# A change to a kernel

A Trainium2 kernel in Tile for eight cores. Each change is traced through the code before it is run; then its result is given, and at the end why.

## The inputs

From the reference program:

~~~python
D_MODEL = 1024
BATCH = 1
SEQ = 1024
DEPTH = 2
CONV_WIDTH_MIX = D_MODEL // 2
CONV_GROUPS = 8
CONV_K = 3
DIFF_HEADS = 4
DIFF_HEAD_DIM = 64
DIFF_WIDTH = DIFF_HEADS * 2 * DIFF_HEAD_DIM
IN_WIDTH = 3 * CONV_WIDTH_MIX + 3 * DIFF_WIDTH
SPLITS = [CONV_WIDTH_MIX, 2 * CONV_WIDTH_MIX, 3 * CONV_WIDTH_MIX,
          3 * CONV_WIDTH_MIX + DIFF_WIDTH, 3 * CONV_WIDTH_MIX + 2 * DIFF_WIDTH]
Q_BLOCK = 128
ROPE_THETA = 10000.0
SUBLN_EPS = 1e-5
RWKV_HEAD = 64
RWKV_HEADS = D_MODEL // RWKV_HEAD
LORA_DECAY = 64
LORA_AAA = 64
LORA_MV = 32
LORA_GATE = 160
GN_EPS = 64e-5
D_FF = 2816
FFN_CONV_K = 3
DN_ALPHA = (2 * DEPTH) ** 0.25
DN_BETA = (8 * DEPTH) ** -0.25
LN_EPS = 1e-5
N_EVEN = (DEPTH + 1) // 2
N_ODD = DEPTH // 2
kernel_name = 'hybrid_shortconv_diffattn_rwkv7_deepnorm'
~~~

The reference program's inputs, by name, type and shape, before any split over the cores:

~~~text
x: bfloat16 [1, 1024, 1024]
ev_w_in: bfloat16 [1, 1024, 3072]
ev_conv_w: bfloat16 [1, 3, 512]
ev_lam_q1: bfloat16 [1, 64]
ev_lam_k1: bfloat16 [1, 64]
ev_lam_q2: bfloat16 [1, 64]
ev_lam_k2: bfloat16 [1, 64]
ev_subln_g: bfloat16 [1, 128]
ev_w_out: bfloat16 [1, 1024, 1024]
rw_mix: bfloat16 [1, 6, 1024]
rw_w_r: bfloat16 [1, 1024, 1024]
rw_w_k: bfloat16 [1, 1024, 1024]
rw_w_v: bfloat16 [1, 1024, 1024]
rw_w_o: bfloat16 [1, 1024, 1024]
rw_w0: bfloat16 [1, 1024]
rw_w1: bfloat16 [1, 1024, 64]
rw_w2: bfloat16 [1, 64, 1024]
rw_a0: bfloat16 [1, 1024]
rw_a1: bfloat16 [1, 1024, 64]
rw_a2: bfloat16 [1, 64, 1024]
rw_g1: bfloat16 [1, 1024, 160]
rw_g2: bfloat16 [1, 160, 1024]
rw_k_k: bfloat16 [1, 1024]
rw_k_a: bfloat16 [1, 1024]
rw_r_k: bfloat16 [1, 16, 64]
rw_gn_g: bfloat16 [1, 1024]
rw_gn_b: bfloat16 [1, 1024]
rw_v0: bfloat16 [0, 1024]
rw_v1: bfloat16 [0, 1024, 32]
rw_v2: bfloat16 [0, 32, 1024]
ffn_w_up: bfloat16 [2, 1024, 5632]
ffn_conv_w: bfloat16 [2, 3, 5632]
ffn_conv_b: bfloat16 [2, 5632]
ffn_w_down: bfloat16 [2, 2816, 1024]
ln1_g: bfloat16 [2, 1024]
ln1_b: bfloat16 [2, 1024]
ln2_g: bfloat16 [2, 1024]
ln2_b: bfloat16 [2, 1024]
~~~

## The kernel

This version passes the check below. Parts that the changes do not touch are left out, as marked.

~~~python
import numpy as np
import ml_dtypes
from concourse import mybir
import concourse.bass as bass
BF = mybir.dt.bfloat16
F32 = mybir.dt.float32
AF = mybir.ActivationFunctionType
OP = mybir.AluOpType
AX = mybir.AxisListType
ALPHA = 4.0 ** 0.25
G8 = [list(range(8))]
T0 = 8
# ... lines 13 to 20 left out
def _const_table():
    i = np.arange(128)
    cols = {}
# ... lines 24 to 52 left out
def _rope():
    inv = 1.0 / (10000.0 ** (np.arange(0, 64, 2, dtype=np.float32) / 64.0))
# ... lines 55 to 61 left out
    k.tc, k.nc, k.ins, k.outs = tc, nc, ins, outs
# ... lines 63 to 65 left out
def bank(k, pool, dt=F32, tag="b"):
    return pool.tile([128, 512 if dt == F32 else 1024], dt, name="bk_" + tag, tag=tag)
def alltoall(k, dst, src, stream):
    tc = k.tc
    with tc.collective(replica_groups=G8, shared_outs=[dst], sems=1, stream=stream) as cc:
        (r,) = cc.sems
        inc = cc.remote_dma_broadcast_einops(dst, src, remote_sem=r, rearrange="R p S f -> S p R f")
        cc.wait_inc(r, inc, acquire=[dst])
def allgather_xT(k, xT, xTl, stream):
    tc = k.tc
    dst = xT[:, :, T0:T0 + 1024].rearrange("p k (r t) -> p k r t", r=8)
    with tc.collective(replica_groups=G8, shared_outs=[dst], sems=1, stream=stream) as cc:
        (r,) = cc.sems
        inc = cc.remote_dma_broadcast_einops(dst, xTl, remote_sem=r, repeat="R p k t -> S p k R t")
# ... lines 80 to 82 left out
def body(k):
    tc, nc, ins, cp, wp = k.tc, k.nc, k.ins, k.cp, k.wp
# ... lines 85 to 101 left out
    k.half = cp.tile([128, 1], F32, name="half")
# ... lines 103 to 109 left out
    ffn(k, 1, k.xT, final=True)
    with tc.sbuf_pool(name="fin", bufs=1) as fp:
        fin = fp.tile([128, 8, 1024], BF, name="fin")
        with tc.collective(replica_groups=G8, shared_outs=[fin[:]], sems=1, stream="fin") as cc:
            (r,) = cc.sems
            inc = cc.remote_dma_broadcast_einops(fin[:], k.xres[:], remote_sem=r, repeat="R p f -> S p R f")
            cc.wait_inc(r, inc, acquire=[fin[:]])
        nc.sync.dma_start(out=k.outs[0][0].rearrange("(r p) d -> p r d", p=128), in_=fin[:])
def load_common(k, lp, pid):
    nc, ins, cp, wp, tc = k.nc, k.ins, k.cp, k.wp, k.tc
# ... lines 120 to 133 left out
def prep_common(k):
# ... lines 135 to 142 left out
        nc.tensor.transpose(pp[0:CW[j], j * 16:j * 16 + 16], k.prow[:, j * 128:j * 128 + CW[j]], k.c["ident"][0:16, 0:16])
    nc.tensor.transpose(pp[:, 64:72], k.vrow[:], k.c["ident"][0:8, 0:8])
# ... lines 145 to 151 left out
    k.b20 = cp.tile([128, 1], F32, name="b20")
    nc.vector.memset(k.b20[:], 0.5 * 20 * float(np.log(2.0)))
def load_wup(k, l):
    nc, ins, wp, pid = k.nc, k.ins, k.wp, k.pid
# ... lines 156 to 159 left out
def load_wdn(k, l, pool, xT):
    nc, ins = k.nc, k.ins
# ... lines 162 to 176 left out
def layer0_mixer(k, lp, pid):
    tc, nc, ins, cp, wp = k.tc, k.nc, k.ins, k.cp, k.wp
    ident = k.c["ident"]
    xtok = []
    for i in range(4):
        t = lp.tile([128, 2, 1024], BF, name=f"xtok{i}", tag="t4k", bufs=4)
        nc.sync.dma_start(out=t[:], in_=ins["x"][0, i * 256:(i + 1) * 256, :].rearrange("(a p) d -> p a d", p=128))
        xtok += [t[:, 0, :], t[:, 1, :]]
    w = lp.tile([128, 8, 448], BF, name="w_in")
    wi = ins["ev_w_in"][0].rearrange("(p k) c -> p k c", k=8)
# ... lines 187 to 193 left out
    nc.sync.dma_start(out=cwr[:], in_=ins["ev_conv_w"][0][:, bass.ds(pid * 64, 64)])
    lamv = lp.tile([128, 4, 64], BF, name="lamv")
    for i, n in enumerate(("ev_lam_q1", "ev_lam_k1", "ev_lam_q2", "ev_lam_k2")):
        nc.sync.dma_start(out=lamv[:, i, :], in_=ins[n][0:1, :].broadcast_to([128, 64]))
    subg16 = lp.tile([128, 1], BF, name="subg16")
    nc.sync.dma_start(out=subg16[:], in_=ins["ev_subln_g"][0].rearrange("(p o) -> p o", o=1))
# ... lines 200 to 204 left out
    nc.vector.tensor_scalar(out=subg[:], in0=subg16[:], scalar1=0.8, scalar2=None, op0=OP.mult)
# ... lines 206 to 209 left out
    nc.vector.tensor_reduce(out=lsum[:], in_=lpr[:], axis=AX.X, op=OP.add)
    lexp = lp.tile([128, 2], F32, name="lexp")
    nc.scalar.activation(out=lexp[:], in_=lsum[:], func=AF.Exp)
    nlam = lp.tile([128, 1], F32, name="nlam")
    nc.vector.scalar_tensor_tensor(out=nlam[:], in0=lexp[:, 1:2], scalar=-0.2, in1=lexp[:, 0:1], op0=OP.add, op1=OP.subtract)
    xT = new_xT(k, "xTx")
    with tc.psum_pool(name="psA", bufs=3) as pA, tc.psum_pool(name="psB", bufs=3) as pB:
        for i in range(8):
            p = bank(k, pB, BF)
            for kk in range(8):
                nc.tensor.transpose(p[:, kk * 128:(kk + 1) * 128], xtok[i][:, kk::8], ident)
            src = p[:].rearrange("p (k t) -> p k t", k=8)
            for q in range(2):
                dst = xT[q][:, :, T0 + i * 128:T0 + (i + 1) * 128]
                if i % 2:
                    nc.scalar.copy(out=dst, in_=src[:, 4 * q:4 * q + 4])
                else:
                    nc.vector.tensor_copy(out=dst, in_=src[:, 4 * q:4 * q + 4])
        cwp = bank(k, k.ps1, BF)
        nc.tensor.transpose(cwp[0:64, 0:3], cwr[:], ident[0:3, 0:3])
        cwc = lp.tile([64, 3], F32, name="cwc")
        nc.vector.tensor_copy(out=cwc[:], in_=cwp[0:64, 0:3])
        def proj(ps, c0, m, h):
            for kk in range(8):
                nc.tensor.matmul(ps[0:m, :], lhsT=w[:, kk, c0:c0 + m],
                                 rhs=xT[kk // 4][:, kk % 4, T0 + h * 512:T0 + h * 512 + 512], start=kk == 0, stop=kk == 7)
        qk = lp.tile([128, 1024], BF, name="qk")
        t1 = lp.tile([128, 1024], F32, name="t1", tag="t4k", bufs=4)
        t2 = lp.tile([128, 1024], F32, name="t2", tag="t4k", bufs=4)
        qT = lp.tile([64, 1024], BF, name="qT")
        kT = lp.tile([64, 1024], BF, name="kT")
        for h in range(2):
            s = slice(h * 512, h * 512 + 512)
            p = bank(k, pA)
            proj(p, 192, 128, h)
            nc.scalar.copy(out=qk[:, s], in_=p[:])
            nc.vector.tensor_mul(out=t1[:, s], in0=p[:], in1=rope[:, 0, s])
            p2 = bank(k, pA)
            nc.tensor.matmul(p2[:], lhsT=k.c["perm"], rhs=qk[:, s], start=True, stop=True)
            nc.vector.tensor_mul(out=t2[:, s], in0=p2[:], in1=rope[:, 1, s])
# ... lines 250 to 252 left out
        for g in range(2):
            p = bank(k, pB)
            for i in range(4):
                for kk in range(8):
                    nc.tensor.matmul(p[:, i * 128:(i + 1) * 128],
                                     lhsT=xT[kk // 4][:, kk % 4, T0 + (g * 4 + i) * 128:T0 + (g * 4 + i + 1) * 128],
                                     rhs=w[:, kk, 320:448], start=kk == 0, stop=kk == 7)
            nc.scalar.copy(out=V[:, g * 4:g * 4 + 4, :].rearrange("p a b -> p (a b)"), in_=p[:])
# ... lines 261 to 263 left out
        for h in range(2):
            s = slice(h * 512, h * 512 + 512)
            p = bank(k, pA)
            proj(p, 0, 128, h)
            nc.scalar.copy(out=gb[:, s], in_=p[0:64, :])
            nc.scalar.copy(out=gc[:, s], in_=p[64:128, :])
            p = bank(k, pA)
            proj(p, 128, 64, h)
# ... lines 272 to 275 left out
        nc.vector.tensor_scalar(out=c1[:], in0=u[:], scalar1=cwc[:, 2:3], scalar2=None, op0=OP.mult)
        nc.vector.scalar_tensor_tensor(out=c1[:, 1:], in0=u[:, :1023], scalar=cwc[:, 1:2], in1=c1[:, 1:], op0=OP.mult, op1=OP.add)
        nc.vector.scalar_tensor_tensor(out=c1[:, 2:], in0=u[:, :1022], scalar=cwc[:, 0:1], in1=c1[:, 2:], op0=OP.mult, op1=OP.add)
        nc.vector.tensor_mul(out=yaf, in0=c1[:], in1=gb[:])
        ya_r = lp.tile([64, 8, 128], BF, name="ya_r")
        alltoall(k, ya_r[:], ya[:], "c0")
    osend = lp.tile([128, 8, 128], F32, name="osend")
    o_r = lp.tile([128, 8, 128], F32, name="o_r")
    with tc.psum_pool(name="psS", bufs=2) as pS, tc.psum_pool(name="psT", bufs=2) as pT, tc.sbuf_pool(name="att", bufs=2) as at:
        for i in range(8):
            n = (i + 1) * 128
            S = pS.tile([128, 1024], F32, name="S")
            for c0 in range(0, n, 512):
                c1_ = min(c0 + 512, n)
                last = c1_ == n
                nc.tensor.matmul(S[:, c0:c1_], lhsT=qT[:, i * 128:(i + 1) * 128], rhs=kT[:, c0:c1_], start=True, stop=not last)
                if last:
                    nc.tensor.matmul(S[:, n - 128:n], lhsT=ident, rhs=k.c["causal"], start=False, stop=True)
            nm = at.tile([128, 1], F32, name="nm")
            nc.vector.tensor_reduce(out=nm[:], in_=S[:, 0:n], axis=AX.X, op=OP.max)
            nc.vector.tensor_scalar(out=nm[:], in0=nm[:], scalar1=-0.125, scalar2=None, op0=OP.mult)
            P = lp.tile([128, 1024], BF, name="P", tag="P", bufs=3)
            rs = at.tile([128, 1], F32, name="rs")
            nc.scalar.activation(out=P[:, 0:n], in_=S[:, 0:n], func=AF.Exp, bias=nm[:], scale=0.125, accum_out=rs[:])
            tp = bank(k, pT, BF)
            for j in range(i + 1):
                nc.tensor.transpose(tp[:, j * 128:(j + 1) * 128], P[:, j * 128:(j + 1) * 128], ident)
            PT = lp.tile([128, 1024], BF, name="PT", tag="PT", bufs=3)
            nc.vector.tensor_copy(out=PT[:, 0:n], in_=tp[:, 0:n])
            rr = at.tile([128, 1], F32, name="rr")
            nc.vector.reciprocal(out=rr[:], in_=rs[:])
            po = bank(k, k.ps1)
            for j in range(i + 1):
                nc.tensor.matmul(po[:, 0:128], lhsT=PT[:, j * 128:(j + 1) * 128], rhs=V[:, j, :], start=j == 0, stop=j == i)
            nc.scalar.activation(out=osend[:, i, :], in_=po[:, 0:128], func=AF.Copy, scale=rr[:])
        alltoall(k, o_r[:], osend[:], "a0")
        prep_common(k)
    with tc.psum_pool(name="psO", bufs=1) as pO, tc.psum_pool(name="psX", bufs=1) as pX:
        y = [pO.tile([128, 512], F32, name=f"y{h}") for h in range(2)]
# ... lines 315 to 318 left out
        nc.vector.scalar_tensor_tensor(out=oc[:], in0=o_r[:, 1::2, :], scalar=nlam[:], in1=o_r[:, 0::2, :], op0=OP.mult, op1=OP.add)
# ... lines 320 to 322 left out
        nc.vector.tensor_reduce(out=ss[:], in_=osq[:], axis=AX.X, op=OP.add)
        nc.vector.tensor_scalar(out=ss[:], in0=ss[:], scalar1=1.0 / 128, scalar2=1e-5, op0=OP.mult, op1=OP.add)
        rstd = lp.tile([128, 4], F32, name="orstd")
        nc.gpsimd.tensor_tensor(out=rstd[:], in0=ss[:], in1=k.half[:].broadcast_to([128, 4]), op=OP.pow)
        ob = lp.tile([128, 4, 128], BF, name="ob")
        nc.vector.tensor_mul(out=ob[:], in0=oc[:], in1=rstd[:].unsqueeze(2).broadcast_to([128, 4, 128]))
        tp = bank(k, k.ps1, BF)
        for h in range(4):
            nc.tensor.transpose(tp[:, h * 128:(h + 1) * 128], ob[:, h, :], ident)
        yb = lp.tile([128, 4, 128], BF, name="yb")
        nc.vector.tensor_scalar(out=yb[:].rearrange("p a b -> p (a b)"), in0=tp[:, 0:512], scalar1=subg[:], scalar2=None, op0=OP.mult)
# ... lines 334 to 336 left out
        layer_norm(k, y, 0, pX)
def layer_norm(k, y, s, pX, final=False):
    tc, nc = k.tc, k.nc
    lngb = k.lngb[s]
    z = k.ap.tile([128, 1024], F32, name="z", tag="z")
    st = k.ap.tile([128, 2, 6], F32, name="st", tag="st")
    mv = k.ap.tile([128, 2], F32, name="mv", tag="mv")
    for h in range(2):
        sl = slice(h * 512, h * 512 + 512)
        nc.vector.scalar_tensor_tensor(out=z[:, sl], in0=k.xres[:, sl], scalar=ALPHA, in1=y[h][:], op0=OP.mult, op1=OP.add)
        nc.vector.bn_stats(out=st[:, h, :], in_=z[:, sl])
    nc.vector.bn_aggr(out=mv[:], in_=st[:].rearrange("p a b -> p (a b)"))
    rs = k.ap.tile([128, 1], F32, name="lnrs", tag="lnrs")
    nc.vector.tensor_scalar(out=rs[:], in0=mv[:, 1:2], scalar1=1e-5, scalar2=None, op0=OP.add)
    nc.gpsimd.tensor_tensor(out=rs[:], in0=rs[:], in1=k.half[:], op=OP.pow)
    if not final:
        nmr = k.ap.tile([128, 1], F32, name="nmr", tag="nmr")
        nc.vector.tensor_scalar(out=nmr[:], in0=mv[:, 0:1], scalar1=rs[:], scalar2=-1.0, op0=OP.mult, op1=OP.mult)
        zv = z[:].rearrange("p (a k) -> p k a", k=8)
        xn = [k.ap.tile([128, 4, 128], BF, name=f"xn{q}", tag=f"xn{q}") for q in range(2)]
        nc.vector.tensor_scalar(out=xn[0][:], in0=zv[:, 0:4], scalar1=mv[:, 0:1], scalar2=rs[:], op0=OP.subtract, op1=OP.mult)
        nc.scalar.activation(out=xn[1][:], in_=zv[:, 4:8], func=AF.Identity, bias=nmr[:], scale=rs[:])
        xT = new_xT(k, f"xT{s + 1}_")
        xTl = [k.ap.tile([128, 4, 128], BF, name=f"xTl{q}", tag=f"xTl{q}") for q in range(2)]
        for q in range(2):
            for e in range(2):
                tp = bank(k, pX, BF, tag=f"t{q}{e}")
                for i in range(2):
                    nc.tensor.transpose(tp[:, i * 128:(i + 1) * 128], xn[q][:, 2 * e + i, :], k.c["ident"])
                for i in range(2):
                    src = tp[:, i * 128:(i + 1) * 128]
                    kk = 4 * q + 2 * e + i
                    g, b = k.lngT[:, s % 2, s // 2, kk:kk + 1], k.lnbT[:, s % 2, s // 2, kk:kk + 1]
                    if e:
                        nc.scalar.activation(out=xTl[q][:, 2 * e + i, :], in_=src, func=AF.Identity, bias=b, scale=g)
                    else:
                        nc.vector.tensor_scalar(out=xTl[q][:, 2 * e + i, :], in0=src, scalar1=g, scalar2=b, op0=OP.mult, op1=OP.add)
            allgather_xT(k, xT[q], xTl[q][:], f"x{s}{q}")
        k.xT, k.xTl = xT, xTl
    xr = k.ap.tile([128, 1024], BF, name=f"xres{s + 1}", tag="xres", bufs=2)
    if final:
        nc.vector.scalar_tensor_tensor(out=z[:], in0=z[:], scalar=mv[:, 0:1], in1=lngb[:, 0, :], op0=OP.subtract, op1=OP.mult)
        nc.vector.scalar_tensor_tensor(out=xr[:], in0=z[:], scalar=rs[:], in1=lngb[:, 1, :], op0=OP.mult, op1=OP.add)
    else:
        nc.vector.scalar_tensor_tensor(out=z[:], in0=z[:], scalar=mv[:, 0:1], in1=lngb[:, 0, :], op0=OP.subtract, op1=OP.mult)
        nc.vector.scalar_tensor_tensor(out=xr[:], in0=z[:], scalar=rs[:], in1=lngb[:, 1, :], op0=OP.mult, op1=OP.add)
    k.xres = xr
def ffn(k, l, xT, final=False):
    tc, nc = k.tc, k.nc
    acts = []
    with tc.sbuf_pool(name=f"wd{l}", bufs=1) as wd, tc.sbuf_pool(name=f"ffn{l}", bufs=2) as fp:
      wdn = load_wdn(k, l, wd, xT)
      with tc.psum_pool(name=f"psF{l}", bufs=3) as pF:
        hps = {}
        def up(j, g, q):
            if q == 0:
                hps[j, g] = pF.tile([128, 1024], F32, name="hp")
            for h in range(2):
                for kk in range(4):
                    nc.tensor.matmul(hps[j, g][0:CW[j], h * 512:h * 512 + 512], lhsT=k.wup[:, 4 * q + kk, g, j * 128:j * 128 + CW[j]],
                                     rhs=xT[q][:, kk, T0 + h * 512:T0 + h * 512 + 512], start=q == 0 and kk == 0, stop=q == 1 and kk == 3)
        for jg in ((0, 0), (0, 1), (1, 0)):
            up(*jg, 0)
        for j in range(3):
            cw = CW[j]
            branch = []
            for g in range(2):
# ... lines 404 to 411 left out
                for h in range(2):
                    s = slice(h * 512, h * 512 + 512)
                    nc.scalar.activation(out=acc[0:cw, s], in_=p[0:cw, s], func=AF.Identity, bias=w(3), scale=w(2))
                    a = max(h * 512, 1)
                    e = h * 512 + 512
                    nc.vector.scalar_tensor_tensor(out=acc[0:cw, a:e], in0=p[0:cw, a - 1:e - 1], scalar=w(1), in1=acc[0:cw, a:e], op0=OP.mult, op1=OP.add)
                    if h == 0:
                        nc.vector.tensor_copy(out=res[0:cw, 0:2], in_=acc[0:cw, 0:2])
                    a = max(h * 512, 2)
                    nc.vector.scalar_tensor_tensor(out=res[0:cw, a:e], in0=p[0:cw, a - 2:e - 2], scalar=w(0), in1=acc[0:cw, a:e], op0=OP.mult, op1=OP.add)
                branch.append(res)
            act = fp.tile([128, 8, 128], BF, name="act", tag="actj", bufs=3)
            af = act[:].rearrange("p a b -> p (a b)")
            for h in range(2):
                s = slice(h * 512, h * 512 + 512)
                sl = fp.tile([128, 512], BF, name="sl", tag="sl")
                nc.scalar.activation(out=sl[0:cw, :], in_=branch[0][0:cw, s], func=AF.Silu)
                nc.vector.tensor_mul(out=af[0:cw, s], in0=sl[0:cw, :], in1=branch[1][0:cw, s])
            ar = fp.tile([128, 8, 128], BF, name="ar", tag="arj", bufs=3)
            alltoall(k, ar[0:cw], act[0:cw], f"f{l}{j}")
            acts.append(ar)
      if l == 0:
          k.wo1 = k.wp.tile([128, 8, 1024], BF, name="wo1", tag="wo")
          nc.sync.dma_start(out=k.wo1[:], in_=k.ins["rw_w_o"][0].rearrange("(r p) c -> p r c", p=128))
          load_wup(k, 1)
          k.lngb += [load_lngb(k, 2)]
      else:
          k.lngb += [load_lngb(k, 3)]
      y = [bank(k, k.ps1) for h in range(2)]
      for j in range(3):
          for r in range(8):
              for h in range(2):
                  nc.tensor.matmul(y[h][:], lhsT=acts[j][0:CW[j], r, :], rhs=wdn[j][0:CW[j], r, h * 512:h * 512 + 512],
                                   start=j == 0 and r == 0, stop=j == 2 and r == 7)
      with_ps(k, y, l, final)
def with_ps(k, y, l, final):
    tc = k.tc
    with tc.psum_pool(name=f"psL{l}", bufs=1) as pX:
        layer_norm(k, y, l * 2 + 1, pX, final)
def load_l1(k):
    nc, ins, cp, wp = k.nc, k.ins, k.cp, k.wp
    mixT = cp.tile([128, 6, 8], BF, name="mixT")
    nc.sync.dma_start(out=mixT[:], in_=ins["rw_mix"][0].rearrange("i (p k) -> p i k", k=8))
    k.rkv = []
    for n, m in (("rw_w_r", 0), ("rw_w_k", 2), ("rw_w_v", 3)):
        wa = wp.tile([128, 8, 128], BF, name=n + "a")
        wb = wp.tile([128, 8, 128], BF, name=n + "b")
        nc.sync.dma_start(out=wa[:], in_=ins[n][0].rearrange("(p k) c -> p k c", k=8))
        nc.gpsimd.tensor_mul(out=wb[:], in0=wa[:], in1=mixT[:, m, :].unsqueeze(2).broadcast_to([128, 8, 128]))
        nc.gpsimd.tensor_sub(out=wa[:], in0=wa[:], in1=wb[:])
        k.rkv.append((wa, wb))
    la = wp.tile([128, 8, 288], BF, name="lora_a")
    lb = wp.tile([128, 8, 288], BF, name="lora_b")
    for n, m, o, wd in (("rw_w1", 1, 0, 64), ("rw_a1", 4, 64, 64), ("rw_g1", 5, 128, 160)):
        nc.sync.dma_start(out=la[:, :, o:o + wd], in_=ins[n][0].rearrange("(p k) c -> p k c", k=8))
        nc.gpsimd.tensor_mul(out=lb[:, :, o:o + wd], in0=la[:, :, o:o + wd], in1=mixT[:, m, :].unsqueeze(2).broadcast_to([128, 8, wd]))
    nc.gpsimd.tensor_sub(out=la[:], in0=la[:], in1=lb[:])
    k.la, k.lb = la, lb
    k.wa2 = wp.tile([128, 128], BF, name="wa2")
    nc.sync.dma_start(out=k.wa2[0:64, :], in_=ins["rw_w2"][0])
    nc.sync.dma_start(out=k.wa2[64:128, :], in_=ins["rw_a2"][0])
    k.g2 = wp.tile([128, 2, 128], BF, name="g2w")
    nc.sync.dma_start(out=k.g2[:, 0, :], in_=ins["rw_g2"][0, 0:128])
    nc.sync.dma_start(out=k.g2[0:32, 1, :], in_=ins["rw_g2"][0, 128:160])
    k.vrow = cp.tile([8, 128], BF, name="vrow")
    nc.vector.memset(k.vrow[:], 0.0)
    for i, n in enumerate(("rw_w0", "rw_a0", "rw_k_k", "rw_k_a", "rw_gn_g", "rw_gn_b")):
        nc.sync.dma_start(out=k.vrow[i:i + 1, :], in_=ins[n][0:1, :])
    nc.sync.dma_start(out=k.vrow[6:7, :], in_=ins["rw_r_k"][0].rearrange("h n -> (h n)").unsqueeze(0))
def lora_local(k, lp):
    tc, nc = k.tc, k.nc
    ls4 = lp.tile([128, 4, 128], BF, name="ls4")
    ls2 = lp.tile([32, 2, 128], BF, name="ls2")
    with tc.psum_pool(name="psLo", bufs=1) as pL:
        p4 = pL.tile([128, 512], F32, name="p4")
        p2 = pL.tile([128, 512], F32, name="p2")
        for i, w in enumerate((k.la, k.lb)):
            for c in range(3):
                m = 128 if c < 2 else 32
                o = p4[:, (2 * i + c) * 128:(2 * i + c + 1) * 128] if c < 2 else p2[0:32, i * 128:(i + 1) * 128]
                for kk in range(8):
                    nc.tensor.matmul(o, lhsT=w[:, kk, c * 128:c * 128 + m], rhs=k.xTl[kk // 4][:, kk % 4, :], start=kk == 0, stop=kk == 7)
        nc.scalar.copy(out=ls4[:].rearrange("p a b -> p (a b)"), in_=p4[:])
        nc.scalar.copy(out=ls2[:].rearrange("p a b -> p (a b)"), in_=p2[0:32, 0:256])
    k.lr4 = lp.tile([128, 4, T0 + 1024], BF, name="lr4")
    k.lr2 = lp.tile([32, 2, T0 + 1024], BF, name="lr2")
    nc.gpsimd.memset(k.lr4[:, :, 0:T0], 0.0)
    nc.gpsimd.memset(k.lr2[:, :, 0:T0], 0.0)
# ... lines 500 to 617 stand in the diff
            def turn(x, out, neg=False):
                p = pW.tile([128, CG, 64], BF, name="pt", tag="b")
                for j in range(CG):
                    for h in HS:
                        nc.tensor.transpose(p[h, j, :], x[h, cols(j)], c["ident"][h, h])
                if neg:
# ... lines 624 to 721 stand in the diff
~~~

## The check

Each version is built for the chip and then run in the instruction-level simulator with its race detector on. The run must end, and the outputs must be finite and agree with the reference within bounds. A version can fail by a data race, a semaphore race, a deadlock, NaN or inf, wrong values, a read of memory that it has not written, or a refusal by the build. The simulator fills memory that was never written with NaN and refuses most reads of bytes that still belong to an earlier tile. Tile gives a tile its slot at its first write; tiles of one tag take their slots in the order in which the code first writes them, while other ready work may be reordered; a deadlock over slots is found when the kernel is built. The race detector takes semaphore waits and drains, with what follows from them, as order. Queue order serves between TensorE's matmuls and transposes, except in the row-tile case below; on another engine it does not order a compute instruction's write after an earlier compute instruction's read, whatever the distance. It also counts as data races, when nothing orders them, two engines on one PSUM bank and 32-partition quadrant, reads included; two matmuls from different row tiles of one tiling mode into one bank and quadrant; and two Pool instructions in which different Q7 cores both read or both write the same 16 partitions, the cores being counted from each operand's start partition. A wait on an engine's compute instruction covers its earlier compute instructions. Most reads of SBUF or PSUM bytes last written under another tensor's name are refused, padding included.

## Change 1, to the kernel above

~~~diff
--- before.py
+++ after.py
@@ -500,118 +500,133 @@
     allgather_xT(k, k.lr4, ls4[:], "lo4")
     allgather_xT(k, k.lr2, ls2[:], "lo2")
 def layer1_mixer(k, lp):
-    tc, nc, ins = k.tc, k.nc, k.ins
-    ident, v_ = k.c["ident"], k.v
+    tc, nc = k.tc, k.nc
+    v_ = k.v
     lora_local(k, lp)
     xT = k.xT
     for q in range(2):
         nc.vector.memset(xT[q][:, :, 0:T0], 0.0)
-    T = lambda n, dt=BF, w=1024, tag=None: lp.tile([128, w], dt, name=n, tag=tag or n)
-    r, k0, v = T("r"), T("k0"), T("v")
-    kkn, sq = T("kkn"), T("sq")
-    sig, cs = T("sig", F32), T("cs", F32)
-    a, g = T("a"), T("g")
-    hwa, hg = T("hwa"), T("hg")
-    hg2 = lp.tile([32, 1024], BF, name="hg2")
     C0 = float(np.exp(-0.5))
-    P, Pi, Pp = T("P"), T("Pi"), T("Pp")
-    inv, ssm = T("inv"), T("ssm", F32)
-    PC = lp.tile([128, 16], F32, name="PC")
-    wo1 = k.wo1
-    with tc.psum_pool(name="psP", bufs=6) as pP:
+    HS = (slice(0, 64), slice(64, 128))
+    SL = (slice(0, 512), slice(512, 1024))
+    CG = 8
+    c = k.c
+    full = lambda n, dt=BF: lp.tile([128, 1024], dt, name=n)
+    half = lambda n, dt=BF, tag=None, bufs=2: lp.tile([128, 512], dt, name=n, tag=tag or n, bufs=bufs)
+    zs = lp.tile([128, 8, 128], BF, name="zs")
+    zr = lp.tile([128, 8, 128], BF, name="zr")
+    zsf = zs[:].rearrange("p a b -> p (a b)")
+    brk = lp.tile([128, 128], BF, name="brk")
+    nc.vector.tensor_scalar(out=brk[:], in0=c["bones"], scalar1=v_["rk"], scalar2=None, op0=OP.mult)
+    st = {}
+    with tc.psum_pool(name="psW", bufs=4) as pW, tc.psum_pool(name="psPo", bufs=2) as pPo:
+        def proj_part(p, w, h, q):
+            for i in range(2):
+                for kk in range(4):
+                    nc.tensor.matmul(p[:], lhsT=w[i][:, 4 * q + kk, :], rhs=xT[q][:, kk, T0 - i + h * 512:T0 - i + h * 512 + 512],
+                                     start=q == 0 and i == 0 and kk == 0, stop=q == 1 and i == 1 and kk == 3)
+        def evac_k(p, h):
+            kkn, k0, sq = half("kkn"), half("k0"), half("sq")
+            ssm = half("ssm", F32)
+            nc.scalar.activation(out=sq[:], in_=p[:], func=AF.Square, scale=v_["kk"])
+            nc.vector.tensor_copy(out=k0[:], in_=p[:])
+            nc.scalar.activation(out=kkn[:], in_=p[:], func=AF.Copy, scale=v_["nkk"])
+            p2 = bank(k, pW)
+            nc.tensor.matmul(p2[:], lhsT=c["bones"], rhs=sq[:], start=True, stop=True)
+            nc.vector.tensor_scalar(out=ssm[:], in0=p2[:], scalar1=1e-24, scalar2=None, op0=OP.max)
+            st["kkn", h], st["k0", h], st["ssm", h] = kkn, k0, ssm
+        def evac(p, n, h):
+            t = half(n)
+            nc.scalar.copy(out=t[:], in_=p[:])
+            st[n, h] = t
         def proj(w, h):
-            p = bank(k, pP)
-            wa, wb = w
-            for kk in range(8):
-                nc.tensor.matmul(p[:], lhsT=wa[:, kk, :], rhs=xT[kk // 4][:, kk % 4, T0 + h * 512:T0 + h * 512 + 512], start=kk == 0, stop=False)
-            for kk in range(8):
-                nc.tensor.matmul(p[:], lhsT=wb[:, kk, :], rhs=xT[kk // 4][:, kk % 4, T0 - 1 + h * 512:T0 - 1 + h * 512 + 512], start=False, stop=kk == 7)
+            p = bank(k, pW)
+            proj_part(p, w, h, 0)
+            proj_part(p, w, h, 1)
             return p
-        for h in range(2):
-            s = slice(h * 512, h * 512 + 512)
-            p = proj(k.rkv[1], h)
-            nc.scalar.activation(out=kkn[:, s], in_=p[:], func=AF.Copy, scale=v_["nkk"])
-            nc.scalar.activation(out=sq[:, s], in_=p[:], func=AF.Square, scale=v_["kk"])
-            nc.vector.tensor_copy(out=k0[:, s], in_=p[:])
-            p = bank(k, pP)
-            nc.tensor.matmul(p[:], lhsT=k.c["bones"], rhs=sq[:, s], start=True, stop=True)
-            nc.vector.tensor_scalar(out=ssm[:, s], in0=p[:], scalar1=1e-24, scalar2=None, op0=OP.max)
-            p = proj(k.rkv[0], h)
-            nc.scalar.copy(out=r[:, s], in_=p[:])
-            p = proj(k.rkv[2], h)
-            nc.scalar.copy(out=v[:, s], in_=p[:])
+        wr, wk, wv = k.rkv
+        first = [bank(k, pW) for _ in range(3)]
+        todo = ((wk, 0), (wk, 1), (wr, 0))
+        for p, (w, h) in zip(first, todo):
+            proj_part(p, w, h, 0)
+        for p, (w, h) in zip(first, todo):
+            proj_part(p, w, h, 1)
+            if w is wk:
+                evac_k(p, h)
+            else:
+                evac(p, "r", h)
         A = lambda t, i, d=0: t[:, i, T0 - d:T0 - d + 1024]
+        hwa, hg = full("hwa"), full("hg")
+        hg2 = lp.tile([32, 1024], BF, name="hg2")
         nc.vector.tensor_add(out=hwa[:], in0=A(k.lr4, 0), in1=A(k.lr4, 2, 1))
         nc.vector.tensor_add(out=hg[:], in0=A(k.lr4, 1), in1=A(k.lr4, 3, 1))
         nc.vector.tensor_add(out=hg2[:], in0=A(k.lr2, 0), in1=A(k.lr2, 1, 1))
+        nc.scalar.activation(out=hg2[:], in_=hg2[:], func=AF.Sigmoid)
+        nc.scalar.activation(out=hg[:], in_=hg[:], func=AF.Sigmoid)
         nc.scalar.activation(out=hwa[0:64, :], in_=hwa[0:64, :], func=AF.Tanh)
-        nc.scalar.activation(out=hg[:], in_=hg[:], func=AF.Sigmoid)
-        nc.scalar.activation(out=hg2[:], in_=hg2[:], func=AF.Sigmoid)
+        evac(proj(wv, 0), "v", 0)
+        sig, a, g = full("sig", F32), full("a"), full("g")
         for h in range(2):
-            s = slice(h * 512, h * 512 + 512)
-            p = bank(k, pP)
+            s = SL[h]
+            p = bank(k, pW)
             nc.tensor.matmul(p[:], lhsT=k.wa2[0:64, :], rhs=hwa[0:64, s], start=True, stop=True)
             nc.scalar.activation(out=sig[:, s], in_=p[:], func=AF.Sigmoid, bias=v_["w0"])
-            p = bank(k, pP)
+            p = bank(k, pW)
             nc.tensor.matmul(p[:], lhsT=k.wa2[64:128, :], rhs=hwa[64:128, s], start=True, stop=True)
             nc.scalar.activation(out=a[:, s], in_=p[:], func=AF.Sigmoid, bias=v_["a0"])
-            p = bank(k, pP)
-            nc.tensor.matmul(p[:], lhsT=k.g2[:, 0, :], rhs=hg[:, s], start=True, stop=False)
-            nc.tensor.matmul(p[:], lhsT=k.g2[0:32, 1, :], rhs=hg2[:, s], start=False, stop=True)
-            nc.scalar.copy(out=g[:, s], in_=p[:])
-        nc.vector.tensor_tensor_scan(out=cs[:], data0=k.c["reset"], data1=sig[:], initial=0.0, op0=OP.mult, op1=OP.add)
-        nc.vector.tensor_sub(out=sig[:], in0=cs[:], in1=sig[:])
-        nc.scalar.activation(out=ssm[:], in_=ssm[:], func=AF.Ln, scale=float(2 ** 20))
-        nc.scalar.activation(out=inv[:], in_=ssm[:], func=AF.Exp, scale=-0.5, bias=k.b20[:])
-        nc.scalar.activation(out=P[:], in_=cs[:], func=AF.Exp, scale=-C0)
-        nc.scalar.activation(out=Pi[:], in_=cs[:], func=AF.Exp, scale=C0)
-        nc.scalar.activation(out=Pp[:], in_=sig[:], func=AF.Exp, scale=-C0)
-        nc.scalar.activation(out=PC[:], in_=cs[:, 63::64], func=AF.Exp, scale=-C0)
-        kf, at, bt, kt, rt, rk, bv = T("kf"), T("at"), T("bt"), T("kt"), T("rt"), T("rk"), T("bv")
-        nc.vector.tensor_mul(out=kkn[:], in0=kkn[:], in1=inv[:])
-        nc.vector.tensor_mul(out=at[:], in0=kkn[:], in1=Pp[:])
-        nc.vector.tensor_mul(out=bt[:], in0=kkn[:], in1=Pi[:])
-        nc.vector.tensor_mul(out=bt[:], in0=bt[:], in1=a[:])
-        nc.vector.tensor_scalar(out=kf[:], in0=a[:], scalar1=v_["ka"], scalar2=v_["1mka"], op0=OP.mult, op1=OP.add)
-        nc.vector.tensor_mul(out=kf[:], in0=kf[:], in1=k0[:])
-        nc.vector.tensor_mul(out=kt[:], in0=kf[:], in1=Pi[:])
-        nc.vector.tensor_mul(out=rt[:], in0=r[:], in1=P[:])
-        nc.vector.scalar_tensor_tensor(out=rk[:], in0=r[:], scalar=v_["rk"], in1=kf[:], op0=OP.mult, op1=OP.mult)
         for h in range(2):
-            s = slice(h * 512, h * 512 + 512)
-            p = bank(k, pP)
-            nc.tensor.matmul(p[:], lhsT=k.c["bones"], rhs=rk[:, s], start=True, stop=True)
-            nc.vector.tensor_mul(out=bv[:, s], in0=p[:], in1=v[:, s])
-    zs = lp.tile([128, 8, 128], BF, name="zs")
-    zr = lp.tile([128, 8, 128], BF, name="zr")
-    wkv(k, lp, at, bt, kt, rt, v, PC, g, bv, zs)
-    alltoall(k, zr[:], zs[:], "z1")
-    with tc.psum_pool(name="psO1", bufs=1) as pO, tc.psum_pool(name="psX1", bufs=1) as pX:
-        y = [pO.tile([128, 512], F32, name=f"y1{h}") for h in range(2)]
-        for rr in range(8):
+            nc.scalar.activation(out=st["ssm", h][:], in_=st["ssm", h][:], func=AF.Ln, scale=float(2 ** 20))
+        def rest():
+            p = proj(wr, 1)
+            evac(p, "r", 1)
+            yield
+            p = proj(wv, 1)
+            evac(p, "v", 1)
+            yield
             for h in range(2):
-                nc.tensor.matmul(y[h][:], lhsT=zr[:, rr, :], rhs=wo1[:, rr, h * 512:h * 512 + 512], start=rr == 0, stop=rr == 7)
-        layer_norm(k, y, 2, pX)
-def wkv(k, lp, at, bt, kt, rt, v, PC, g, bv, zs):
-    tc, nc, c = k.tc, k.nc, k.c
-    NG, CG = 2, 8
-    HS = (slice(0, 64), slice(64, 128))
-    mask = lambda n: c[n].unsqueeze(1).broadcast_to([128, CG, 64])
-    zsf = zs[:].rearrange("p a b -> p (a b)")
-    S = lp.tile([128, 64], BF, name="S0", tag="S", bufs=3)
-    nc.vector.memset(S[:], 0.0)
-    with tc.psum_pool(name="psW", bufs=6) as pW:
-        def bankW():
-            return pW.tile([128, CG, 64], F32, name="pw", tag="b")
+                p = bank(k, pW)
+                nc.tensor.matmul(p[:], lhsT=k.g2[:, 0, :], rhs=hg[:, SL[h]], start=True, stop=False)
+                nc.tensor.matmul(p[:], lhsT=k.g2[0:32, 1, :], rhs=hg2[:, SL[h]], start=False, stop=True)
+                nc.scalar.copy(out=g[:, SL[h]], in_=p[:])
+                yield
         def mm(out, lhsT, rhs, start=True, stop=True):
             for h in HS:
                 nc.tensor.matmul(out[h], lhsT=lhsT[h], rhs=rhs[h], start=start, stop=stop)
-        def st(n, w=64):
-            return lp.tile([128, CG, w], BF, name=n, tag="w_" + n, bufs=2)
-        for gi in range(NG):
-            cols = lambda j: slice(gi * 512 + j * 64, gi * 512 + (j + 1) * 64)
+        def wt(n, w=64, bufs=2):
+            return lp.tile([128, CG, w], BF, name=n, tag="w_" + n, bufs=bufs)
+        mask = lambda n: c[n].unsqueeze(1).broadcast_to([128, CG, 64])
+        cols = lambda j: slice(j * 64, (j + 1) * 64)
+        S0 = lp.tile([128, 64], BF, name="S0", tag="S", bufs=3)
+        nc.vector.memset(S0[:], 0.0)
+        st["S"] = S0
+        def stream(gi):
+            s = SL[gi]
+            kkn, k0, ssm, r, v = (st[n, gi] for n in ("kkn", "k0", "ssm", "r", "v"))
+            cs = half("cs", F32)
+            nc.vector.tensor_tensor_scan(out=cs[:], data0=c["reset"][:, 0:512], data1=sig[:, s], initial=0.0, op0=OP.mult, op1=OP.add)
+            inv, P, Pi, Pp = half("inv"), half("P"), half("Pi"), half("Pp")
+            nc.scalar.activation(out=inv[:], in_=ssm[:], func=AF.Exp, scale=-0.5, bias=k.b20[:])
+            nc.vector.tensor_sub(out=sig[:, s], in0=cs[:], in1=sig[:, s])
+            yield
+            nc.scalar.activation(out=Pi[:], in_=cs[:], func=AF.Exp, scale=C0)
+            nc.scalar.activation(out=Pp[:], in_=sig[:, s], func=AF.Exp, scale=-C0)
+            at, bt, kt, rt, kf, rkf, bv = (half(n) for n in ("at", "bt", "kt", "rt", "kf", "rkf", "bv"))
+            nc.vector.tensor_mul(out=kkn[:], in0=kkn[:], in1=inv[:])
+            nc.vector.tensor_scalar(out=kf[:], in0=a[:, s], scalar1=v_["ka"], scalar2=v_["1mka"], op0=OP.mult, op1=OP.add)
+            nc.vector.tensor_mul(out=bt[:], in0=kkn[:], in1=a[:, s])
+            nc.vector.tensor_mul(out=kf[:], in0=kf[:], in1=k0[:])
+            yield
+            nc.scalar.activation(out=P[:], in_=cs[:], func=AF.Exp, scale=-C0)
+            PC = lp.tile([128, CG], F32, name="PC", tag="PC", bufs=2)
+            nc.scalar.activation(out=PC[:], in_=cs[:, 63::64], func=AF.Exp, scale=-C0)
+            nc.vector.tensor_mul(out=bt[:], in0=bt[:], in1=Pi[:])
+            nc.vector.tensor_mul(out=at[:], in0=kkn[:], in1=Pp[:])
+            nc.vector.tensor_mul(out=kt[:], in0=kf[:], in1=Pi[:])
+            nc.vector.tensor_mul(out=rt[:], in0=r[:], in1=P[:])
+            nc.gpsimd.tensor_mul(out=rkf[:], in0=r[:], in1=kf[:])
+            yield
             def prod(lt, rt_):
-                p = bankW()
+                p = pW.tile([128, CG, 64], F32, name="pw", tag="b")
                 for j in range(CG):
                     mm(p[:, j, :], lt[:, cols(j)], rt_[:, cols(j)])
                 return p
@@ -624,98 +639,138 @@
                     nc.scalar.activation(out=out, in_=p[:], func=AF.Copy, scale=-1.0)
                 else:
                     nc.scalar.copy(out=out, in_=p[:])
-            X, XT, AT = st("X"), st("XT"), st("AT")
+            def each(lt, rt_, w=64):
+                p = pW.tile([128, CG, w], F32, name="pw", tag="b")
+                for j in range(CG):
+                    mm(p[:, j, :], lt[:, j, :], rt_[:, j, :])
+                return p
+            X, XT, AT = wt("X"), wt("XT"), wt("AT")
             p = prod(bt, at)
-            nc.vector.tensor_copy(out=AT[:], in_=p[:])
-            nc.vector.tensor_mul(out=XT[:], in0=AT[:], in1=mask("nM0T"))
-            nc.vector.tensor_add(out=XT[:], in0=XT[:], in1=mask("eye64"))
+            nc.scalar.copy(out=AT[:], in_=p[:])
             p = prod(at, bt)
             nc.vector.tensor_mul(out=X[:], in0=p[:], in1=mask("nM0"))
+            nc.vector.tensor_mul(out=XT[:], in0=AT[:], in1=mask("nM0T"))
             nc.vector.tensor_add(out=X[:], in0=X[:], in1=mask("eye64"))
-            AKT, RBT, RKT = st("AKT"), st("RBT"), st("RKT")
-            p = prod(kt, at)
-            nc.vector.tensor_mul(out=AKT[:], in0=p[:], in1=mask("sT"))
-            p = prod(bt, rt)
-            nc.vector.tensor_mul(out=RBT[:], in0=p[:], in1=mask("niT"))
-            p = prod(kt, rt)
-            nc.vector.tensor_mul(out=RKT[:], in0=p[:], in1=mask("iT"))
-            R, Bt, Kt, Vt = st("R", 128), st("Bt"), st("Kt"), st("Vt")
-            turn(at, R[:, :, 0:64])
-            turn(bt, Bt[:], neg=True)
-            turn(kt, Kt[:])
-            turn(v, Vt[:])
-            p = bankW()
-            for j in range(CG):
-                mm(p[:, j, :], AKT[:, j, :], Vt[:, j, :])
-            nc.scalar.copy(out=R[:, :, 64:128], in_=p[:])
+            nc.vector.tensor_add(out=XT[:], in0=XT[:], in1=mask("eye64"))
+            Am = []
             for l in range(1, 6):
-                Am = st("Am")
-                nc.vector.tensor_mul(out=Am[:], in0=AT[:], in1=mask(f"nM{l}T"))
-                p = bankW()
-                for j in range(CG):
-                    mm(p[:, j, :], Am[:, j, :], X[:, j, :])
-                Y = st("Y")
+                t = wt(f"Am{l}", bufs=1)
+                nc.gpsimd.tensor_mul(out=t[:], in0=AT[:], in1=mask(f"nM{l}T"))
+                Am.append(t)
+            yield
+            AKT, RBT, RKT = wt("AKT"), wt("RBT"), wt("RKT")
+            R, Bt, Kt, Vt = wt("R", 128), wt("Bt"), wt("Kt"), wt("Vt")
+            def side():
+                p = prod(kt, at)
+                nc.vector.tensor_mul(out=AKT[:], in0=p[:], in1=mask("sT"))
+                turn(v, Vt[:])
+                yield
+                p = each(AKT, Vt)
+                nc.scalar.copy(out=R[:, :, 64:128], in_=p[:])
+                turn(at, R[:, :, 0:64])
+                yield
+                p = prod(bt, rt)
+                nc.vector.tensor_mul(out=RBT[:], in0=p[:], in1=mask("niT"))
+                turn(bt, Bt[:], neg=True)
+                yield
+                p = prod(kt, rt)
+                nc.vector.tensor_mul(out=RKT[:], in0=p[:], in1=mask("iT"))
+                turn(kt, Kt[:])
+                yield
+                p = bank(k, pW)
+                nc.tensor.matmul(p[:], lhsT=brk[:], rhs=rkf[:], start=True, stop=True)
+                nc.vector.tensor_mul(out=bv[:], in0=p[:], in1=v[:])
+                yield
+            sd = side()
+            for l in range(1, 6):
+                p = each(Am[l - 1], X)
+                Y = wt("Y")
                 nc.scalar.copy(out=Y[:], in_=p[:])
-                p = bankW()
-                for j in range(CG):
-                    mm(p[:, j, :], Y[:, j, :], XT[:, j, :])
+                next(sd, None)
+                yield
+                XTn = wt("XT")
+                p = each(Y, XT)
                 if l < 5:
-                    p2 = bankW()
-                    for j in range(CG):
-                        mm(p2[:, j, :], XT[:, j, :], Y[:, j, :])
-                    Xn = st("X")
+                    p2 = each(XT, Y)
+                    Xn = wt("X")
                     nc.vector.tensor_add(out=Xn[:], in0=p2[:], in1=X[:])
                     X = Xn
-                XTn = st("XT")
                 nc.vector.tensor_add(out=XTn[:], in0=p[:], in1=XT[:])
                 XT = XTn
-            W = st("W", 128)
+                yield
+            W = wt("W", 128)
             for q in range(2):
                 p = pW.tile([128, 4, 128], F32, name="pw2", tag="b")
                 for j in range(4):
                     mm(p[:, j, :], XT[:, q * 4 + j, :], R[:, q * 4 + j, :])
                 nc.scalar.copy(out=W[:, q * 4:q * 4 + 4, :], in_=p[:])
-            G, Q = st("G"), st("Q")
-            p = bankW()
-            for j in range(CG):
-                mm(p[:, j, :], W[:, j, 0:64], Bt[:, j, :])
+            yield
+            G, Q = wt("G"), wt("Q")
+            p = each(W[:, :, 0:64], Bt)
             nc.vector.tensor_add(out=G[:], in0=p[:], in1=mask("eye64"))
-            p = bankW()
-            for j in range(CG):
-                mm(p[:, j, :], W[:, j, 0:64], RBT[:, j, :])
-            nc.vector.tensor_add(out=Q[:], in0=p[:], in1=rt[:, gi * 512:gi * 512 + 512].rearrange("p (a b) -> p a b", b=64))
-            po = bankW()
-            for j in range(CG):
-                mm(po[:, j, :], RBT[:, j, :], W[:, j, 64:128], True, False)
-                mm(po[:, j, :], RKT[:, j, :], Vt[:, j, :], False, False)
-                mm(po[:, j, :], Q[:, j, :], S[:], False, True)
-                if gi * CG + j < 15:
-                    ps = k.ps1.tile([128, 64], F32, name="pS", tag="b")
-                    mm(ps[:], Bt[:, j, :], W[:, j, 64:128], True, False)
-                    mm(ps[:], Kt[:, j, :], Vt[:, j, :], False, False)
-                    mm(ps[:], G[:, j, :], S[:], False, True)
-                    S = lp.tile([128, 64], BF, name="S", tag="S", bufs=3)
-                    nc.vector.tensor_scalar(out=S[:], in0=ps[:], scalar1=PC[:, gi * CG + j:gi * CG + j + 1], scalar2=None, op0=OP.mult)
-            m = lp.tile([128, CG], F32, name="gnm", tag="gnm", bufs=2)
-            nc.vector.tensor_reduce(out=m[:], in_=po[:], axis=AX.X, op=OP.add)
-            nc.vector.tensor_scalar(out=m[:], in0=m[:], scalar1=1.0 / 64, scalar2=None, op0=OP.mult)
-            d = lp.tile([128, CG, 64], F32, name="gnd", tag="gnd", bufs=2)
-            bc = lambda t: t[:].unsqueeze(2).broadcast_to([128, CG, 64])
-            nc.vector.tensor_sub(out=d[:], in0=po[:], in1=bc(m))
-            d2 = lp.tile([128, CG, 64], F32, name="gnd2", tag="gnd2", bufs=1)
-            nc.scalar.activation(out=d2[:], in_=d[:], func=AF.Square)
-            q_ = lp.tile([128, CG], F32, name="gnq", tag="gnq", bufs=2)
-            nc.vector.tensor_reduce(out=q_[:], in_=d2[:], axis=AX.X, op=OP.add)
-            nc.vector.tensor_scalar(out=q_[:], in0=q_[:], scalar1=1.0 / 64, scalar2=64e-5, op0=OP.mult, op1=OP.add)
-            nc.gpsimd.tensor_tensor(out=q_[:], in0=q_[:], in1=k.half[:].broadcast_to([128, CG]), op=OP.pow)
-            on = st("on")
-            nc.vector.tensor_mul(out=on[:], in0=d[:], in1=bc(q_))
-            p = pW.tile([128, CG, 64], BF, name="pt2", tag="b")
-            for j in range(CG):
-                for h in HS:
-                    nc.tensor.transpose(p[h, j, :], on[h, j, :], c["ident"][h, h])
-            sl = slice(gi * 512, gi * 512 + 512)
-            og = lp.tile([128, 512], BF, name="og", tag="og", bufs=2)
-            nc.scalar.activation(out=og[:], in_=p[:].rearrange("p a b -> p (a b)"), func=AF.Identity, bias=k.v["gnb"], scale=k.v["gng"])
-            nc.vector.tensor_add(out=og[:], in0=og[:], in1=bv[:, sl])
-            nc.vector.tensor_mul(out=zsf[:, sl], in0=og[:], in1=g[:, sl])
+            p = each(W[:, :, 0:64], RBT)
+            nc.vector.tensor_add(out=Q[:], in0=p[:], in1=rt[:].rearrange("p (a b) -> p a b", b=64))
+            yield
+            for u in range(2):
+                po = pPo.tile([128, 4, 64], F32, name="po")
+                for jj in range(4):
+                    j = u * 4 + jj
+                    S = st["S"]
+                    if gi * CG + j < 15:
+                        ps = k.ps1.tile([128, 64], F32, name="pS", tag="b")
+                        mm(ps[:], Bt[:, j, :], W[:, j, 64:128], True, False)
+                        mm(ps[:], Kt[:, j, :], Vt[:, j, :], False, False)
+                        mm(ps[:], G[:, j, :], S[:], False, True)
+                        Sn = lp.tile([128, 64], BF, name="S", tag="S", bufs=3)
+                        nc.vector.tensor_scalar(out=Sn[:], in0=ps[:], scalar1=PC[:, j:j + 1], scalar2=None, op0=OP.mult)
+                        st["S"] = Sn
+                    mm(po[:, jj, :], RBT[:, j, :], W[:, j, 64:128], True, False)
+                    mm(po[:, jj, :], RKT[:, j, :], Vt[:, j, :], False, False)
+                    mm(po[:, jj, :], Q[:, j, :], S[:], False, True)
+                    yield
+                small = lambda n: lp.tile([128, 4], F32, name=n, tag=n, bufs=2)
+                m, q_ = small("gnm"), small("gnq")
+                nc.vector.tensor_reduce(out=m[:], in_=po[:], axis=AX.X, op=OP.add)
+                nc.vector.tensor_scalar(out=m[:], in0=m[:], scalar1=1.0 / 64, scalar2=None, op0=OP.mult)
+                d = lp.tile([128, 4, 64], F32, name="gnd", tag="gnd", bufs=2)
+                bc = lambda t: t[:].unsqueeze(2).broadcast_to([128, 4, 64])
+                nc.vector.tensor_sub(out=d[:], in0=po[:], in1=bc(m))
+                d2 = lp.tile([128, 4, 64], F32, name="gnd2", tag="gnd2", bufs=2)
+                nc.scalar.activation(out=d2[:], in_=d[:], func=AF.Square)
+                yield
+                nc.vector.tensor_reduce(out=q_[:], in_=d2[:], axis=AX.X, op=OP.add)
+                nc.vector.tensor_scalar(out=q_[:], in0=q_[:], scalar1=1.0 / 64, scalar2=64e-5, op0=OP.mult, op1=OP.add)
+                nc.gpsimd.tensor_tensor(out=q_[:], in0=q_[:], in1=k.half[:].broadcast_to([128, 4]), op=OP.pow)
+                on = lp.tile([128, 4, 64], BF, name="on", tag="on", bufs=2)
+                nc.vector.tensor_mul(out=on[:], in0=d[:], in1=bc(q_))
+                yield
+                p = pW.tile([128, 4, 64], BF, name="pt2", tag="b")
+                for jj in range(4):
+                    for h in HS:
+                        nc.tensor.transpose(p[h, jj, :], on[h, jj, :], c["ident"][h, h])
+                hs = slice(u * 256, u * 256 + 256)
+                gs = slice(gi * 512 + u * 256, gi * 512 + u * 256 + 256)
+                og = lp.tile([128, 256], BF, name="og", tag="og", bufs=2)
+                nc.scalar.activation(out=og[:], in_=p[:].rearrange("p a b -> p (a b)"), func=AF.Identity, bias=v_["gnb"], scale=v_["gng"])
+                nc.vector.tensor_add(out=og[:], in0=og[:], in1=bv[:, hs])
+                nc.vector.tensor_mul(out=zsf[:, gs], in0=og[:], in1=g[:, gs])
+                yield
+        g0, rs_ = stream(0), rest()
+        for _ in range(3):
+            next(g0)
+            next(rs_, None)
+        for _ in rs_:
+            next(g0, None)
+        g1 = stream(1)
+        live = [g0, g1]
+        while live:
+            for x in list(live):
+                if next(x, "end") == "end":
+                    live.remove(x)
+    alltoall(k, zr[:], zs[:], "z1")
+    with tc.psum_pool(name="psO1", bufs=1) as pO, tc.psum_pool(name="psX1", bufs=1) as pX:
+        y = [pO.tile([128, 512], F32, name=f"y1{h}") for h in range(2)]
+        for h in range(2):
+            for rr in range(8):
+                nc.tensor.matmul(y[h][:], lhsT=zr[:, rr, :], rhs=k.wo1[:, rr, h * 512:h * 512 + 512], start=rr == 0, stop=rr == 7)
+        layer_norm(k, y, 2, pX)
~~~

### Trace

1. The diff, in order.
 - Prelude: the 1024-wide tiles become `half` tiles ([128,512], tag by name, bufs 2) and `full` tiles. `brk`, `zs` and `zr` are new in position.
 - PSUM: `psP` becomes `psW` (bufs 4) plus `psPo` (bufs 2). Projections are split by `q` in `proj_part`.
 - `rest()`: a generator for r1, v1 and the two halves of `g`.
 - `wt`: working tiles with tag `"w_" + n`, bufs 2 by default. `Am1` to `Am5` have bufs 1.
 - `stream(gi)`: a generator for the decay products, level loop, W/G/Q, state chain and group norm. `side()` is nested in it.
 - Driver: four segments of g0 against `rest`, then g0 and g1 in turn. State is passed in `st["S"]`.
 - Tail: `alltoall` and the output matmul with swapped loops.

2. PSUM banks. `psW` 4 and `psPo` 2 make 6. The `k.ps1` bufs count is in a left-out line. The mixer of layer 0 holds `psA` 3 and `psB` 3 beside `ps1`, so 6 banks beside it already fit. `ffn` takes two `ps1` banks at once. `po` is 4·64·4 = 1024 bytes and `pw2` is 4·128·4 = 2048 bytes, each within a bank. Closed.

3. Does the start block the four slots of `psW`? `first` holds three tiles; `evac_k` then takes a fourth, `p2`, for the sum of squares. The next `p2` needs a slot: `first[0]` has been read by Square, `tensor_copy` and Copy, none of which waits on a later bank. It is released. Accumulation: `start=q == 0 and i == 0 and kk == 0`, then 14 middle matmuls, then `stop=q == 1 and i == 1 and kk == 3`: 16 matmuls per bank. Each group has its bank alone, so the interleaving of three groups clears no other group's bits. Closed.

4. Operands of the early part. `sq`, `k0`, `kkn` and `ssm` are written before their reads, and `st` carries the halves. The `T0 - i` column for h=0 is 7, written by `memset(xT[q][:, :, 0:T0], 0.0)`. `nc.gpsimd.tensor_mul(out=rkf...)` and the `Am` products read only SBUF (`r`, `kf`, `AT`, a constant table), so the Trainium skill's PSUM rule (GpSimd cannot access PSUM) is kept. `brk` scales row p of `bones` by rk[p]; with `rkf` as rhs this gives the same sum over p of bones·rk·r·kf. Closed.

5. Driver positions. Segments of `stream`: 1 ends after the `sig` subtraction, 2 after `kf`, 3 after `rkf`, 4 after the `Am` loop. Level l has segment 5+2(l−1) for Y and 6+2(l−1) for the new XT and X. So level 1 is 5–6, level 2 is 7–8, level 3 is 9–10, level 5 is 13–14. W is 15, G/Q is 16.
 `rest` has four yields. `for _ in range(3)` runs three of them and three segments of g0; `for _ in rs_` gets the fourth yield and runs g0's segment 4. Then round n of the `while` traces g0 segment n+4, followed by g1 segment n.

6. Do two slots of tag `w_X` suffice for both streams? Call g0's tiles A0, A1, … and g1's B0, B1, …. The lines are `X, XT, AT = wt("X"), ...` in segment 4, and `Xn = wt("X")` with `nc.vector.tensor_add(out=Xn[:], in0=p2[:], in1=X[:])` in the second half of a level. The tag has no `gi` in it, so both streams share the two slots.
 - A0: segment 4, first slot.
 - A1: g0 segment 6 (round 2), second slot; A0's last read is this add.
 - A2: g0 segment 8 (round 4), takes A0's slot; A1's last read is this add.
 - B0: g1 segment 4 (round 4, after g0's), takes A1's slot.
 - A3: g0 segment 10 (round 6), needs a slot now.
 Occupants at that point: A2, which the add writing A3 itself reads as `in1`, and B0.

7. Can B0 be released before A3 is written? B0 is read in g1 segment 5 (`each(Am[l - 1], X)`) and then in g1 segment 6 by the add that writes B1. Segment 6 of g1 is round 6, after g0's segment 10, so B1 follows A3 in tag order. B1 needs a slot as well. Thus A3 waits on A2 or B0; A2 is released only after A3's own instruction; B0 is released only after B1's instruction, which follows A3 in the tag. That is a cycle. Reordering other work does not break it: with A2 and B0 both live, neither A3 nor B1 has a slot. Putting B0 after A4 would break it, but B0's first write precedes A3's in code order.

8. Does the same hold for `w_XT`? XT0, XT1 and XT2 of g0 come in segments 4, 6 and 8, then g1's first XT in round 4, then g0's `XTn` in segment 10, whose add reads XT2. g1's first XT is held for its own `XTn` in its segment 6. The same cycle stands, so a second tag has it too. Nothing in the printed code gives these tags more slots: `def wt(n, w=64, bufs=2)` and plain calls `wt("Xn"...)`-style do not override it; correctly quoted, the calls are `wt("X")` and `wt("XT")`.

9. `Am1` to `Am5` with one slot: g1's Am5 write (segment 4) waits for g0's level 5 read (segment 13). Nothing in g0 before that needs g1's Am5, so by itself this is only a delay on GpSimd. Closed.

10. The state chain, were the build to go on. g0's steps j=0..3 are segments 17–20, three norm segments follow (21–23), and j=4 is segment 24. g1's segment 17 (its j=0, global step 8) is round 17, with g0 at segment 21. `S = st["S"]` there is the state after g0's step 3, not after step 7; then g0's j=4 in round 20 reads a state that g1 has advanced. The chunk recurrence is mixed, so values would be wrong. This is a second, later fault.

11. Tail. `y1` banks are separate, each with its own start at rr=0 and stop at rr=7 after the loop swap. `zs` halves are written by both streams over columns 0–511 and 512–1023 through `gs`, before `alltoall`. Closed.

12. Ranking. The slot cycle on `w_X` and `w_XT` is fixed by the traced order and is met at build time, before any number is computed. The mixed state chain is certain too but needs a run. No operand refused by the hardware rules was found, and the SBUF total cannot be formed from the printed lines. The forecast is a deadlock over slots, found by the build.

Verdict before the run: it deadlocks (chance of passing: 3 in 100).

### Result

The version deadlocked.

~~~text
concourse.bass_interp.DeadlockException: Deadlock detected!
Tile Am4_1777 (needed by I-1778, InstTensorTensor from kernel.py::658) is waiting for a slot of tag 'w_Am4' of pool 'l1a' (bufs=1); all of that tag's slots are held by Am4_1503.
Tile Am5_1779 (needed by I-1780, InstTensorTensor from kernel.py::658) is waiting for a slot of tag 'w_Am5' of pool 'l1a' (bufs=1); all of that tag's slots are held by Am5_1505.
Tile XT_1898 (needed by I-1935, InstTensorTensor from kernel.py::698) is waiting for a slot of tag 'w_XT' of pool 'l1a' (bufs=2); all of that tag's slots are held by XT_1691, XT_1730.
Tile X_1933 (needed by I-1934, InstTensorTensor from kernel.py::696) is waiting for a slot of tag 'w_X' of pool 'l1a' (bufs=2); all of that tag's slots are held by X_1726, X_1729.
If the tiles on a line above must be live at the same time, raise bufs= for their tag or give some of them another tag.
Core 0, ins I-1972, InstTensorTensor from kernel.py::696 deadlocked waiting for instruction I-1934, InstTensorTensor from kernel.py::696 to start in instruction I-1972
Core 0, ins I-1973, InstTensorTensor from kernel.py::698 deadlocked waiting for instruction I-1935, InstTensorTensor from kernel.py::698 to start in instruction I-1973
Core 0, ins I-1975, InstMatmult from kernel.py::594 deadlocked waiting for instruction I-1934, InstTensorTensor from kernel.py::696 to complete in instruction I-1975
Core 0, ins I-1976, InstMatmult from kernel.py::594 deadlocked waiting for instruction I-1934, InstTensorTensor from kernel.py::696 to complete in instruction I-1976
Core 0, ins I-1976, InstMatmult from kernel.py::594 deadlocked waiting for instruction I-1975, InstMatmult from kernel.py::594 to start in instruction I-1976
Core 0, ins I-1977, InstMatmult from kernel.py::594 deadlocked waiting for instruction I-1975, InstMatmult from kernel.py::594 to start in instruction I-1977
Core 0, ins I-1978, InstMatmult from kernel.py::594 deadlocked waiting for i
~~~

## Trying a fix

Steps 6 to 8 found this: the message's X_1933 waits for X_1726 and X_1729, and XT_1898 for XT_1691 and XT_1730, with bufs=2. A third slot in both tags opens the cycle. The second fault, in step 10, needs stream 1's chain held until step 7 is done.

~~~diff
--- before.py
+++ after.py
@@ -600,4 +600,5 @@
         nc.vector.memset(S0[:], 0.0)
         st["S"] = S0
+        st["steps"] = 0
         def stream(gi):
             s = SL[gi]
@@ -645,5 +646,5 @@
                     mm(p[:, j, :], lt[:, j, :], rt_[:, j, :])
                 return p
-            X, XT, AT = wt("X"), wt("XT"), wt("AT")
+            X, XT, AT = wt("X", bufs=3), wt("XT", bufs=3), wt("AT")
             p = prod(bt, at)
             nc.scalar.copy(out=AT[:], in_=p[:])
@@ -689,9 +690,9 @@
                 next(sd, None)
                 yield
-                XTn = wt("XT")
+                XTn = wt("XT", bufs=3)
                 p = each(Y, XT)
                 if l < 5:
                     p2 = each(XT, Y)
-                    Xn = wt("X")
+                    Xn = wt("X", bufs=3)
                     nc.vector.tensor_add(out=Xn[:], in0=p2[:], in1=X[:])
                     X = Xn
@@ -712,4 +713,6 @@
             nc.vector.tensor_add(out=Q[:], in0=p[:], in1=rt[:].rearrange("p (a b) -> p a b", b=64))
             yield
+            while st["steps"] < gi * CG:
+                yield
             for u in range(2):
                 po = pPo.tile([128, 4, 64], F32, name="po")
@@ -728,4 +731,5 @@
                     mm(po[:, jj, :], RKT[:, j, :], Vt[:, j, :], False, False)
                     mm(po[:, jj, :], Q[:, j, :], S[:], False, True)
+                    st["steps"] = gi * CG + j + 1
                     yield
                 small = lambda n: lp.tile([128, 4], F32, name=n, tag=n, bufs=2)
~~~

With A2 and B0 live, A3 takes the third slot and frees A2 for B1; XT runs alike. The Am waits then end at g0's own level reads. Stream 1 starts its chain after g0's j=7 and reads the state of step 7. The two extra slots cost 2 KiB per partition, likely within the unseen SBUF total. Numbers or races that the deadlock hid remain the risk; a pass is likelier. Chance of passing: 84 in 100.

The patched version was refused by the build.

~~~text
ValueError: Not enough space for pool "l1a" with 117.40625 kb per partition, max_allocated=0 in MemoryType.SB. There was 116.71875 kb per partition left
Pool allocated at kernel.py:108
~~~

### A second try, on top of the first

The first try's patch fell short in space: the build now stops at pool l1a, before any slot is given, so neither cure has been tested. The pool wants 117.40625 KiB per partition and 116.71875 KiB are left, 0.6875 KiB too much. The third slots of w_X and w_XT added 8·64·2 = 1024 bytes each, so the pool stood at 115.40625 KiB before. Both slots are needed. A repair can free one slot elsewhere. `AT` serves: it is written and, for the last time, read within segment 4, by the mask products for XT and Am1 to Am5. Stream 1 writes its AT only in its own segment 4, after those reads in code order. One slot for w_AT therefore brings the pool to 116.40625 KiB and leaves the gnd2 slots alone.

~~~diff
--- before.py
+++ after.py
@@ -646,5 +646,5 @@
                     mm(p[:, j, :], lt[:, j, :], rt_[:, j, :])
                 return p
-            X, XT, AT = wt("X", bufs=3), wt("XT", bufs=3), wt("AT")
+            X, XT, AT = wt("X", bufs=3), wt("XT", bufs=3), wt("AT", bufs=1)
             p = prod(bt, at)
             nc.scalar.copy(out=AT[:], in_=p[:])
~~~

The pool now fits with 0.3125 KiB to spare. Stream 1's AT waits for g0's mask products on Pool and VectorE; those depend only on g0's AT, the constant masks and g0's first-written XT and Am tiles, so no cycle closes. Pools opened later in the same region could still lack space, though the message names only l1a. The slot cure and the held state chain still await their first run, so a hidden race or wrong value remains possible. Chance of passing: 84 in 100.

The patched version passed the check.

The run confirms that the patched version fits and passes; it was not run on a chip. The patch cures both faults, though the `while` hold was never tested alone. Stream 1's `AT` now waits for g0's masks; its chain has to wait for g0's, since step 8 reads the state of step 7. "likely within the unseen SBUF total" guessed at left-out lines and was wrong. "before any slot is given" is not in the message, which names only the pool's space.

## Why change 1 failed

The rule that decides the case is given with the check: tiles of one tag are first written in code order. `wt` puts no `gi` in its tags, so both streams draw on the same slots. Before the change the same two-slot tags served, because `for gi in range(NG)` finished one group before the next began, and this also kept the state chain in order.

On a chip. The build stops while the instructions are being ordered, so no program exists and nothing reaches a chip.

The trace in hindsight. Steps 5 to 8 decided it: the segment count, round 4 for g1's first tiles and round 6 for the blocked adds, agrees with the run. The misquoted call in step 8 is put right in that same step. The one-slot masks of step 9 appear in the message for `Am4` and `Am5`, as a result of the ring; the patched version keeps their single slots and passes. Step 10's mixed state chain was never run without its cure; its rounds recount correctly, and the patched version holds g1 in `while st["steps"] < gi * CG:`. Step 12 left the SBUF total open, and the first try failed on it.

To carry over. When a serial loop becomes interleaved generators, list for each shared tag the first writes in traced order, and check that no new tile finds every slot held by a tile whose release needs the new tile's own instruction or a later write of that tag.
